# A change to a kernel

A Trainium2 kernel in raw Bass. Each change is traced through the code before it is run; then its result is given, and at the end why.

## The inputs

From the reference program:

~~~python
D_MODEL = 1024
BATCH = 1
SEQ = 1024
DEPTH = 2
DEC_BATCH = 8
DEC_SEQ = 4
PAST_LEN = 8192
PAGE_SIZE = 128
N_EVEN = (DEPTH + 1) // 2
N_ODD = DEPTH // 2
GLA_HEADS = 4
GLA_V_WIDTH = D_MODEL // 2
GLA_DV = GLA_V_WIDTH // GLA_HEADS
GLA_DK = GLA_DV // 2
GLA_K_WIDTH = GLA_HEADS * GLA_DK
GLA_RANK = 16
GLA_TAU = 16.0
GLA_CHUNK = 16
S5_WIDTH = D_MODEL - GLA_V_WIDTH
S5_GROUP = 16
S5_GROUPS = S5_WIDTH // S5_GROUP
S5_STATE = 64
LRU_WIDTH = D_MODEL
LRU_BLOCKS = 8
LRU_BLOCK = LRU_WIDTH // LRU_BLOCKS
LRU_C = 8.0
CONV_WIDTH = 4
D_FF = 4 * D_MODEL
NORM_EPS = 1e-6
EVEN_IN_WIDTH = 2 * GLA_K_WIDTH + 2 * GLA_V_WIDTH + GLA_RANK + S5_WIDTH
kernel_name = 'hybrid_gla_s5_rglru_step'
~~~

The reference program's inputs, by name, type and shape:

~~~text
x_prompt: float32 [1, 1024, 1024]
x_sample: float32 [8, 4, 1024]
state_gla: float32 [1, 8, 4, 64, 128]
state_s5_re: float32 [1, 8, 32, 64]
state_s5_im: float32 [1, 8, 32, 64]
state_lru: float32 [1, 8, 1024]
state_conv: float32 [1, 8, 3, 1024]
norm_mix_even: float32 [1, 1024]
w_in_even: float32 [1, 1024, 2064]
gla_w_a2: float32 [1, 16, 256]
gla_b_a2: float32 [1, 256]
gla_norm: float32 [1, 512]
s5_a_re: float32 [1, 32, 64]
s5_a_im: float32 [1, 32, 64]
s5_log_dt: float32 [1, 32]
s5_b_re: float32 [1, 32, 64, 16]
s5_b_im: float32 [1, 32, 64, 16]
s5_c_re: float32 [1, 32, 16, 64]
s5_c_im: float32 [1, 32, 16, 64]
s5_d: float32 [1, 32, 16]
s5_w_glu: float32 [1, 512, 512]
s5_b_glu: float32 [1, 512]
w_out_even: float32 [1, 1024, 1024]
norm_mix_odd: float32 [1, 1024]
w_in_odd: float32 [1, 1024, 2048]
conv_w: float32 [1, 4, 1024]
conv_b: float32 [1, 1024]
lru_w_r: float32 [1, 8, 128, 128]
lru_b_r: float32 [1, 1024]
lru_w_i: float32 [1, 8, 128, 128]
lru_b_i: float32 [1, 1024]
lru_lam: float32 [1, 1024]
w_out_odd: float32 [1, 1024, 1024]
norm_mlp: float32 [2, 1024]
w_up: float32 [2, 1024, 4096]
w_down: float32 [2, 4096, 1024]
norm_final: float32 [1024]
~~~

## The kernel

This version passes the check below. Parts that the changes do not touch are left out, as marked.

~~~python
from contextlib import ExitStack
import concourse.bass as bass
from concourse import mybir
F32 = mybir.dt.float32
F32R = mybir.dt.float32r
ALU = mybir.AluOpType
ACT = mybir.ActivationFunctionType
P = 128
D = 1024
KT = D // P
SEQ = 1024
NB, NS = 8, 4
T = SEQ + NB * NS
CH = 352
NCH = T // CH
FT = 4 * D // P
# ... lines 17 to 37 left out
        self.eng, self.sem, self.n, self.var, self.per = eng, sem, 0, None, 0
# ... lines 39 to 45 left out
    def link(self, ins):
        self.run(ins)
        self.wait()
    def loop(self, var, per):
        self.var, self.per, self.first = var, per, self.n
# ... lines 51 to 53 left out
def index(names):
    return {name: n for n, name in enumerate(names)}
HG = FT // 2
# ... lines 57 to 68 left out
ORDER = (6, 7, 4, 5, 2, 3, 0, 1)
# ... lines 70 to 81 left out
XW = CH
UNIT = 512
RING, SPARE, NRING = (3, 0, 1), 2, 6
F0, F1 = 1, 0
UP_MARKS, DOWN_MARKS = 11, KT
X_PARTS = 36
STEP_MARKS, STEP_EVS, STEP_UNITS = UP_MARKS + DOWN_MARKS, 6 + KT, 12
AFTER = {"u0": 2, "u1": 3, "u2": 5, "u3": 6, "u4": 7, "u5": 8, "u6": 9, "u7": 11,
         "d0": 13, "d1": 15, "d2": 17, "d3": 19}
LAST_MARK = UP_MARKS + STEP_MARKS * (HG - 1)
LAST_EV = 6 + STEP_EVS * (HG - 1)
LAST_UNIT = 8 + STEP_UNITS * (HG - 1)
X_ORDER = (ORDER, tuple(range(KT)))
X_ROWS = ((4, 5, 6, 7, 2, 3, 0, 1), tuple(range(KT)))
# ... lines 96 to 117 left out
GC = 128
NGC = SEQ // GC
BL = 16
NBL = GC // BL
# ... lines 122 to 125 left out
def trunk_kernel(nc, x_t, w_stream, w_mlp, par_d, par5_d, cst_d, w_a2, w_ri, st_gla, odd_lru, odd_conv,
# ... lines 127 to 133 left out
    with ExitStack() as ctx:
        def sem(name):
            return ctx.enter_context(nc.semaphore(name))
        def sb(stack, name, shape, dt=F32):
            return stack.enter_context(nc.sbuf_tensor(name, shape, dt))
# ... lines 139 to 151 left out
        WR = sb(ctx, "WR", [P, RAW, 1024])
        WH = sb(ctx, "WH", [P, SLOTS, 1024], F32R)
# ... lines 154 to 157 left out
        TT = sb(ctx, "TT", [P, 4, T])
# ... lines 159 to 205 left out
                S = sb(gla, "S", [P, 2, P])
# ... lines 207 to 209 left out
        X = sb(ctx, "X", [P, KT, T])
        RS = sb(ctx, "RS", [P, T])
        with ExitStack() as area:
            HH = sb(area, "HH", [P, 4, T], F32R)
            HL = sb(area, "HL", [P, 4, T], F32R)
# ... lines 215 to 223 left out
        acc = ctx.enter_context(nc.psum_tensor("acc", [P, 2, NCH, 512], F32))
# ... lines 225 to 230 left out
        XS = LA[:, 0, :]
# ... lines 232 to 256 left out
        w_hi, w_ready, v_free = sem("w_hi"), sem("w_ready"), sem("v_free")
# ... lines 258 to 267 left out
        fin_used = sem("fin_used")
        y_ready = sem("y_ready")
        xh_done, xl_done = sem("xh_done"), sem("xl_done")
        mark = [sem("mark0"), sem("mark1")]
        evict = [sem("evict0"), sem("evict1")]
# ... lines 273 to 279 stand in the diff
        ur_done, xa_ready, wo_ready = sem("ur_done"), sem("xa_ready"), sem("wo_ready")
        st_ready, z_done = sem("st_ready"), sem("z_done")
        s5_done, s5_read = sem("s5_done"), sem("s5_read")
        g_silu = sem("g_silu")
        lg_dve, lg_act = sem("lg_dve"), sem("lg_act")
# ... lines 285 to 291 left out
        sm_done, smc_ready, smk_ready = sem("sm_done"), sem("smc_ready"), sem("smk_ready")
# ... lines 293 to 299 left out
        def p_col(name, n):
            return par[:, PAR[name][0] + n:PAR[name][0] + n + 1]
# ... lines 302 to 309 left out
        def cols_of(c):
            return slice(c * CH, (c + 1) * CH)
# ... lines 312 to 314 left out
        def read_wait(eng, name):
            t = ACC[name]
            eng.wait_ge(acc_read[t % 2], t // 2 + 1)
# ... lines 318 to 331 left out
        def xs(layer, name, i, part):
# ... lines 333 to 339 left out
            row = X_ROWS[layer][n // 3]
            return (XH, XL)[part][:, row, n % 3 * XW:(n % 3 + 1) * XW]
        def x_temp(name, i):
            n = 3 * i + ("c3", "c2", "c4").index(name)
            return HB[:, 4 * (n // 6):4 * (n // 6) + 2, :].rearrange("p a b -> p (a b)")[:, n % 6 * XW:(n % 6 + 1) * XW]
        def ring(w, u):
            at = u % NRING % 2 * UNIT
            return w[:, RING[u % NRING // 2], at:at + UNIT]
        W_A11, W_A12 = WR[:, F0, 0:UNIT], WR[:, F0, UNIT:2 * UNIT]
        W_A21, W_A22 = WR[:, F1, 0:UNIT], WR[:, F1, UNIT:2 * UNIT]
        W_SUM = cst[:, :]
# ... lines 351 to 353 left out
        SN = [TT[:, 2, n * XW:(n + 1) * XW] for n in range(3)]
        def down_bank(m):
            return acc[:, (m + 1) % 2, :, 0:CH]
# ... lines 357 to 376 left out
        def _(sp):
# ... lines 378 to 475 left out
            for i, k in enumerate(ORDER):
# ... lines 477 to 481 left out
                sp.dma_start(X[:, k, :], xz_scr[k]).then_inc(x_in[k], 16)
# ... lines 483 to 485 left out
            def load_mlp(layer):
                def load(slot, n, units):
                    sp.wait_ge(u_ready[layer], units)
                    sp.dma_start(WR[:, slot, :], w_mlp[layer, n]).then_inc(raw_in[layer][slot], 16)
                last = STREAM["eo3"] if layer == 0 else STREAM[f"outo{KT - 1}"]
                for slot, tile in ((F0, last - 1), (F1, last)):
                    split_wait(sp, tile)
                    sp.dma_start(WR[:, slot, :], w_mlp[layer, 1 - slot]).then_inc(raw_in[layer][slot], 16)
# ... lines 494 to 506 left out
            sp.wait_ge(u_ready[0], LAST_UNIT + 4)
# ... lines 508 to 520 left out
        def _(pool):
# ... lines 522 to 528 left out
            def weight_sums(layer):
                def s1(raws):
                    pool.wait_ge(raw_in[layer][F1], raws)
                    pool.tensor_tensor(W_SUM, W_A21, W_A22, ALU.add).then_inc(u_sum, 1)
                def s2(units):
                    pool.wait_ge(u_ready[layer], units + 2)
                    pool.tensor_tensor(W_SUM, W_SUM, W_A11, ALU.subtract).then_inc(u_sum, 1)
                def s4(units):
                    pool.wait_ge(u_ready[layer], units + 4)
                    pool.tensor_tensor(W_SUM, W_A12, W_SUM, ALU.subtract).then_inc(u_sum, 1)
                def s3(count):
                    pool.wait_ge(u_sum, count)
                    pool.tensor_tensor(W_A11, W_A11, W_A21, ALU.subtract).then_inc(u_sum, 1)
                def sums(units, earlier, raws, count):
                    pool.wait_ge(u_ready[layer], earlier)
                    s1(raws)
# ... lines 545 to 571 stand in the diff
            weight_sums(0)
            weight_sums(1)
            for m in range(1, KT):
                pool.wait_ge(fin_sq, m + 1)
                if m > 1:
                    pool.wait_ge(fin_add, m - 1)
                total = TT[:, 3, cols_of(0)]
                pool.tensor_tensor(total, total, TT[:, (m - 1) % 3, cols_of(0)], ALU.add).then_inc(fin_add, 1)
        @block.tensor
        def _(pe):
            def mm(out, lhs, rhs, start, stop):
                return pe.matmul(out, lhs, rhs, start=start, stop=stop)
# ... lines 584 to 587 left out
            def product(t, slots, cols, ops, nk=KT, xn=None, ks=None, free=False, beside=None, passes=PASSES):
                ks = ks or range(nk)
                for at, k in enumerate(ks):
                    if xn is not None:
                        pe.wait_ge(xl_done, xn + at + 1)
# ... lines 593 to 721 left out
            def values(tiles, beside=None):
                n = STREAM["v0"]
                for j in tiles:
# ... lines 725 to 727 left out
                    for b in range(3):
# ... lines 729 to 733 left out
                        at = (3 * j + b) * GC
# ... lines 735 to 783 left out
            def gla_front(it):
# ... lines 785 to 794 left out
                for i in range(NBL):
                    at, keys = (c * NBL + i) * 2 * BL, (i + 1) * BL
# ... lines 797 to 844 left out
            def sample_outputs(p):
# ... lines 846 to 849 left out
                for e in range(2):
                    h, at = 2 * p + e, p * 64 + e * 32
# ... lines 852 to 921 left out
            for j in range(2, KT):
# ... lines 923 to 925 left out
                product(t, lambda k: n % SLOTS, lambda k: (j % 2) * 512 + k * P, XOPS, ks=(2, 3, 0, 1) if last else range(4),
                        free=last)
# ... lines 928 to 931 left out
            def mlp(layer, r):
                def segment(out, unit, name, start, stop, chain=False, wait=False):
                    for i in range(4):
                        if wait:
                            pe.wait_ge(xs_ready, X_PARTS * layer + X_COUNT[layer][name, i])
# ... lines 937 to 940 left out
                    last.then_inc(mark[layer], 1)
                def up(u0, units, evs, snaps, first=False):
                    def ready(j):
                        pe.wait_ge(u_ready[layer], units + (j + 1))
                    ready(0)
                    if not first:
                        pe.wait_ge(evict[layer], evs - 1)
                    segment(B_CHAIN, u0, "b11", True, False, True, wait=first)
                    if first:
                        read_wait(pe, "oute6" if layer == 0 else "outo6")
                        read_wait(pe, "oute7" if layer == 0 else "outo7")
                    segment(B_F0, u0, "p1", True, False, wait=first)
                    ready(1)
                    pe.wait_ge(snap, 3 * HG * layer + snaps + 1)
                    segment(B_CHAIN, u0 + 1, "t1", False, False, True, wait=first)
# ... lines 956 to 958 left out
                    segment(B_P24, u0 + 2, "b21", True, True, wait=first)
                    segment(B_F0, u0 + 2, "p2", False, True, wait=first)
                    ready(3)
                    pe.wait_ge(snap, 3 * HG * layer + snaps + 2)
                    segment(B_CHAIN, u0 + 3, "t2", False, False, True, wait=first)
                    ready(4)
                    segment(B_P3, u0 + 4, "b22", True, True, wait=first)
                    ready(5)
                    pe.wait_ge(snap, 3 * HG * layer + snaps + 3)
                    segment(B_CHAIN, u0 + 5, "t3", False, True, True, wait=first)
                    ready(6)
                    if not first:
                        pe.wait_ge(evict[layer], evs)
                    segment(B_F1, u0 + 6, "p1", True, False)
                    ready(7)
                    pe.wait_ge(evict[layer], evs + 1)
                    segment(B_P24, u0 + 7, "n4", True, True, wait=first)
                    segment(B_F1, u0 + 7, "p2", False, True)
# ... lines 977 to 983 stand in the diff
                            pe.wait_ge(u_ready[layer], units + (m // 2 + 1))
                        pe.wait_ge(evict[layer], evs(m))
# ... lines 986 to 992 stand in the diff
                    pe.wait_ge(fin_add, SSQ_N)
                    mm(ms[:, 0, 0:CH], ones[:, :], TT[:, 3, cols_of(0)], True, True).then_inc(sum_done, 1)
                def add_square(q):
                    c, m = q // KT, q % KT
                    pe.wait_ge(fin_sq, q + 1)
                    if q == 2 * KT:
                        pe.wait_ge(sum_read, 10)
                    mm(ms[:, c % 2, 0:CH], ones[:, :], TT[:, m % 4, cols_of(c)], m == 0, m == KT - 1)\
                        .then_inc(sum_done if m == KT - 1 else fin_used, 1)
                def last_down(u0):
                    pe.wait_ge(u_ready[layer], LAST_UNIT + 4)
                    pe.wait_ge(h_ready, FT * layer + FT)
                    for c in range(NCH):
                        for m in range(KT):
                            q = c * KT + m
                            b = q % 6
                            if q in (0, 3):
                                pe.wait_ge(evict[layer], LAST_EV - (q == 0))
                            if q >= 6:
# ... lines 1012 to 1018 stand in the diff
                                first_sum()
                            if q >= KT + 4:
                                add_square(q - 4)
                    for q in range(NCH * KT - 4, NCH * KT):
# ... lines 1023 to 1025 left out
                else:
                    pe.wait_ge(sum_read, 6)
                up(0, 0, 0, 0, True)
                with pe.Fori(0, HG - 1) as i:
                    units, evs = i * STEP_UNITS + 8, i * STEP_EVS + 6
# ... lines 1031 to 1037 stand in the diff
            def gate_of(n, r):
                name = "ri"[r]
                t = ACC[f"{name}{n}"]
                if r == 0:
                    pe.wait_ge(conv_done, n + 1)
                    pe.wait_ge(wri_in[n % 2], 16 * (n // 2 + 1))
                claim(t)
                for c in range(NCH):
                    last = mm(acc[:, t % 2, c, 0:CH], WRI[:, n % 2, r, :], HB[:, n, c * CH:(c + 1) * CH], True, True)
                last.then_inc(acc_done[t % 2], 1)
            pe.wait_ge(evict[0], LAST_EV + KT - 1)
            project("xb0", "xb0", xn=SPLIT["norm2"])
            pe.wait_ge(evict[0], LAST_EV + KT)
# ... lines 1051 to 1069 left out
        G_NORM = ["g_mix_even", "g_mlp0", "g_mix_odd", "g_mlp1", "g_final"]
        @block.scalar
        def _(act):
            def first_hi(k):
                act.wait_ge(x_in[k], 16)
                act.activation(XH[:, k, :], X0[:, k, :], ACT.Identity, scale=p_col(G_NORM[0], k)).then_inc(xh_done, 1)
# ... lines 1076 to 1078 left out
            def first_root():
# ... lines 1080 to 1085 left out
                act.activation(cut(RS0), bank(t), ACT.Ln, bias=few[:, 0:1], scale=1.0 / D).then_inc(acc_read[t % 2], 1)
                read_wait(act, "norm0")
                act.activation(RS0, RS0, ACT.Exp, scale=-0.5).then_inc(rs_done, 1)
                act.wait_ge(col_read, 1)
                act.activation(rs_col[:, 0:NGC], rs_col[:, 0:NGC], ACT.Exp, scale=-0.5)
                act.activation(rs_col[0:32, NGC:NGC + 1], rs_col[0:32, NGC:NGC + 1], ACT.Exp, scale=-0.5).then_inc(col_read, 1)
            def hi(n, loads=0):
# ... lines 1093 to 1096 left out
                act.activation(WH[:, n % SLOTS, :], WR[:, n % RAW, :], ACT.Copy).then_inc(w_hi, 1)
# ... lines 1098 to 1104 left out
            def square(r, i, k):
                if i >= 4:
                    act.wait_ge(ssq_add, SSQ_N * (r - 1) + i - 3)
                act.activation(TT[:, (i - 1) % 3 if i else 3, :], X[:, k, :], ACT.Square).then_inc(sq_done, 1)
            def unit_hi(layer, u, source):
# ... lines 1110 to 1112 left out
                act.activation(out, source, ACT.Copy).then_inc(u_hi[layer], 1)
            def up_hi(layer, j, u, free, raws, sums):
                if free is not None:
                    act.wait_ge(mark[layer], free)
                if j in (0, 2):
                    act.wait_ge(raw_in[layer][F0], raws)
                elif j in (6, 7):
                    act.wait_ge(raw_in[layer][F1], raws)
                else:
                    act.wait_ge(u_sum, 4 * HG * layer + sums + {1: 1, 3: 2, 4: 3, 5: 4}[j])
                unit_hi(layer, u, up_source(j))
            def down_hi(layer, j, u, free, raws):
                act.wait_ge(mark[layer], free)
                for f in (F0, F1):
                    act.wait_ge(raw_in[layer][f], raws)
                unit_hi(layer, u, down_source(j))
            def x_split(r):
                layer = r // 2
                order = X_ORDER[layer]
                def free_row(n):
                    q = n // 3
                    if layer == 0 and q < 4:
                        return
                    if q == KT - 1:
                        done_wait(act, "oute7" if layer == 0 else "outo7")
                    else:
                        act.wait_ge(x_free, q - 3 if layer == 0 else 3 + KT - 1 + q + 1)
                def plain(name, i, k, c):
                    if name != "b11":
                        free_row(X_SLOT[name, i])
                    act.activation(xs(layer, name, i, 0), X[:, k, c * XW:(c + 1) * XW], ACT.Identity, scale=p_col(G_NORM[r], k))\
                       .then_inc(xs_hi, 1)
                def b11(i):
                    plain("b11", i, order[i], 0)
                def t1(i):
                    act.wait_ge(xs_temp, KT * layer + i + 1)
                    act.activation(xs(layer, "t1", i, 0), x_temp("c3", i), ACT.Identity, scale=p_col(G_NORM[r], order[i]))\
# ... lines 1150 to 1155 stand in the diff
                def sum_of(name, i):
                    act.wait_ge(xs_temp, KT * layer + 4 + i + 1)
                    free_row(X_SLOT[name, i])
                    temp = x_temp({"t2": "c2", "t3": "c3"}[name], i)
# ... lines 1160 to 1166 stand in the diff
                act.wait_ge(mark[layer], after)
                act.activation(SN[n], B_CHAIN, ACT.Copy).then_inc(snap, 1)
# ... lines 1169 to 1175 stand in the diff
                else:
                    act.wait_ge(xl_done, SPLIT["mix"] + KT)
                for j in range(KT):
                    read_wait(act, f"oute{j}" if layer == 0 else f"outo{j}")
                    if j < 4:
                        b11(j)
                        if layer == 0:
# ... lines 1183 to 1188 stand in the diff
                        at = 2 * (1, 3, 5).index(j) if layer == 0 else 2 * (j - 4)
                        up_hi(layer, at, at, None, 16, 0)
                        up_hi(layer, at + 1, at + 1, None, 16, 0)
                    if layer == 1 and j == KT - 2:
                        for i in range(4):
                            p1(i)
                        for i in range(3):
                            outer(i)
                        sum_of("t2", 0)
                        sum_of("t2", 1)
                    if layer == 0 and j >= 4:
                        for i in {4: (0,), 5: (1,), 6: (2,), 7: ()}[j]:
                            outer(i)
                        if j == KT - 2:
                            sum_of("t2", 0)
                            sum_of("t2", 1)
                act.wait_ge(ssq_add, SSQ_N * (r - 1) + 6)
                snapshot(layer, 0, 1)
                outer(3)
                sum_of("t2", 2)
                sum_of("t2", 3)
                for i in range(4):
                    b22(i)
                snapshot(layer, 1, 3)
                for i in range(4):
                    sum_of("t3", i)
                up_hi(layer, 6, 6, 2, 16, 0)
                up_hi(layer, 7, 7, 3, 16, 0)
# ... lines 1217 to 1222 stand in the diff
                    act.activation(xs(layer, "n4", i, 0), x_temp("c4", i), ACT.Copy).then_inc(xs_hi, 1)
            def residual(r):
                def x_hi(i, k):
                    act.activation(XH[:, k, :], X[:, k, :], ACT.Identity, scale=p_col(G_NORM[r], k)).then_inc(xh_done, 1)
                for m in range(KT):
                    act.wait_ge(evict[0], LAST_EV + m + 1)
                    if m == 0:
                        act.wait_ge(h_ready, FT)
                    x_hi(m, m)
                    square(r, m, m)
                    if m == 4:
                        act.wait_ge(mark[0], LAST_MARK + 4)
                        hi(POOL_LOADS + 1)
                act.wait_ge(mark[0], LAST_MARK + KT)
# ... lines 1237 to 1243 left out
                act.activation(RS[:, :], RS[:, :], ACT.Exp, scale=-0.5).then_inc(rs_ready, 1)
            def last_norm():
                def root(c):
                    act.wait_ge(sum_done, 9 + c + 1)
                    row = RS[:, cols_of(c)]
                    act.activation(row, ms[:, c % 2, 0:CH], ACT.Ln, bias=few[:, 0:1], scale=1.0 / D).then_inc(sum_read, 1)
                    act.wait_ge(sum_read, 9 + c + 1)
                    act.activation(row, row, ACT.Exp, scale=-0.5).then_inc(rs_ready, 1)
                act.wait_ge(h_ready, FT + FT)
                for c in range(NCH):
                    for m in range(KT):
# ... lines 1255 to 1260 left out
                        row = m % 4 if c else (m - 1) % 3 if m else 3
                        act.activation(TT[:, row, cols_of(c)], X[:, m, cols_of(c)], ACT.Square).then_inc(fin_sq, 1)
# ... lines 1263 to 1265 left out
            def read_ab(q):
                s5_done_wait(act, f"ab{q}t")
                act.activation(WIN[:, :, :, :].rearrange("p r g n -> p r (g n)"), ms[:, :, :], ACT.Copy).then_inc(s5_read, 1)
# ... lines 1269 to 1271 left out
                act.activation(T7[:, :].rearrange("p (c g) -> p g c", g=GQ), ms[:, 0, 0:P].rearrange("p (g c) -> p g c", g=GQ), ACT.Copy).then_inc(s5_read, 1)
# ... lines 1273 to 1279 left out
            def read_cd_back(q):
                flat = VV(q).rearrange("p r q n -> p (r q n)")
                s5_done_wait(act, f"cd{q}b")
                act.activation(flat[:, 6 * YW:8 * YW], ms[:, 0, 0:2 * YW], ACT.Copy).then_inc(s5_read, 1)
# ... lines 1284 to 1286 left out
            def read_ef(q, halves=(0, 1)):
                for half in halves:
# ... lines 1289 to 1291 left out
                    act.activation(G[:, 4 * half * YW:4 * (half + 1) * YW].rearrange("p (j e n) -> p e j n", e=2, n=YW),
                                   ms[:, :, 0:2 * YW].rearrange("p e (j n) -> p e j n", n=YW), ACT.Copy).then_inc(s5_read, 1)
# ... lines 1294 to 1443 left out
            def z_hi(k):
                act.activation(XH[:, k, :], ZS[k], ACT.Copy).then_inc(xh_done, 1)
# ... lines 1446 to 1454 left out
            def read_kt(it):
# ... lines 1456 to 1458 left out
                act.activation(KTR[:, it % 2, :], ms[:, 0, 0:P], ACT.Copy).then_inc(kt_ready, 1)
            for m in range(4):
                t = ACC[f"glu{m}"]
                done_wait(act, f"glu{m}")
                act.activation(bank(t), bank(t), ACT.Sigmoid, bias=p_col("b_glu", m)).then_inc(glu_sig, 1)
                if m == 3:
                    read_kt(0)
                read_wait(act, f"glu{m}")
                act.activation(XH[:, 4 + m, :], ZS[m], ACT.Copy).then_inc(xh_done, 1)
# ... lines 1468 to 1473 left out
            for it in range(2 * NGC):
# ... lines 1475 to 1479 left out
                act.activation(K[:, p, c * GC:(c + 1) * GC], glb[:, GLB[2 + b], GC:2 * GC], ACT.Copy).then_inc(o_read, 1)
# ... lines 1481 to 1492 left out
            act.activation(K[:, :, SEQ:T], four[:, :, 1, :], ACT.Copy).then_inc(so_read, 1)
# ... lines 1494 to 1498 left out
            def head_hi(h):
                act.wait_ge(gg_done, h + 1)
                act.activation(XH[:, h, :], (Q, K)[h % 2][:, h // 2, :], ACT.Copy).then_inc(xh_done, 1)
            for first in (0, 2):
                for h in (first, first + 1):
                    t = ACC[f"head{h}"]
                    done_wait(act, f"head{h}")
                    act.activation(cut(TT[:, h % 2, :]), bank(t), ACT.Ln, bias=few[:, 0:1], scale=1.0 / P)\
                       .then_inc(acc_read[t % 2], 1)
                for h in (first, first + 1):
                    read_wait(act, f"head{h}")
                    act.activation(TT[:, h % 2, :], TT[:, h % 2, :], ACT.Exp, scale=-0.5).then_inc(head_rs, 1)
                if first == 0:
# ... lines 1512 to 1514 left out
            head_hi(2)
            head_hi(3)
            act.wait_ge(ez_done, UNITS)
            hi(STREAM["eo3"])
            def mlp(layer):
# ... lines 1520 to 1529 stand in the diff
                        rounded(u, i * 2 + (u + 1), m)
                    snapshot(layer, 0, m + 1, e)
                    up_hi(layer, 5, 13, m, None, i * 4 + 4)
                    up_hi(layer, 6, 14, m + AFTER["u0"], i * 32 + 32, None)
                    snapshot(layer, 1, m + 3)
                    up_hi(layer, 7, 15, m + AFTER["u1"], i * 32 + 32, None)
                    snapshot(layer, 2, m + 6)
# ... lines 1537 to 1539 left out
                    squared(0, i * 2 + 3)
# ... lines 1541 to 1543 left out
                            up_hi(layer, j, 20 + j, m + AFTER[after], i * 32 + 64, i * 4 + 8)
                        elif j < 4:
                            down_hi(layer, j, 20 + j, m + AFTER[after], i * 32 + 64)
                    following(0, "u6")
                    squared(1, i * 2 + 4)
# ... lines 1549 to 1568 stand in the diff
                act.wait_ge(lam_dve, 1)
                act.activation(spt[:, :], spt[:, :], ACT.Exp).then_inc(act_step, 1)
                act.wait_ge(act_step, 3)
                act.activation(spt[:, :], spt[:, :], ACT.Ln, bias=1.0).then_inc(lam_act, 1)
            def load_ri(n):
                act.dma_start(WRI[:, n % 2, :, :], w_ri[n]).then_inc(wri_in[n % 2], 16)
# ... lines 1575 to 1582 left out
            def decays_of(n):
# ... lines 1584 to 1588 left out
                read_wait(act, f"r{n}")
                if n:
                    act.wait_ge(states_done, n)
                act.activation(TT[:, 3, :], TT[:, 0, :], ACT.Tanh, scale=sp4[:, n:n + 1]).then_inc(gates_done, 1)
                act.activation(TT[:, 2, :], TT[:, 0, :], ACT.Exp, scale=sp8[:, n:n + 1]).then_inc(gates_done, 1)
                act.wait_ge(gates_done, 3 * n + 1)
                act.activation(TT[:, 3, :], TT[:, 3, :], ACT.Sqrt).then_inc(gates_done, 1)
            def inputs_of(n):
                t = ACC[f"i{n}"]
                done_wait(act, f"i{n}")
                act.activation(cut(TT[:, 1, :]), bank(t), ACT.Sigmoid, bias=p_col("b_i", n)).then_inc(acc_read[t % 2], 1)
            def gelu_gate(m):
                read_wait(act, f"gate{m}")
                act.activation(TT[:, 0, :], TT[:, 0, :], ACT.Gelu_apprx_tanh).then_inc(gelu_done, 1)
            def mix_hi(k):
                act.wait_ge(hb_ready, k + 1)
                act.activation(XH[:, k, :], HB[:, k, :], ACT.Copy).then_inc(xh_done, 1)
            for n in range(2):
                read_wait(act, f"xb{n}")
                hi(STREAM[f"xb{n}"] + SLOTS)
            act.wait_ge(lam_dve, 2)
            for n in range(KT - 1):
# ... lines 1611 to 1617 left out
                if n < KT - 2:
                    read_wait(act, f"xb{n + 2}")
# ... lines 1620 to 1630 left out
            read_wait(act, f"r{n}")
            act.activation(TT[:, 3, :], XP[:, 0:T], ACT.Tanh, scale=sp4[:, n:n + 1]).then_inc(gates_done, 1)
            free_hi(0)
            act.activation(TT[:, 2, :], XP[:, 0:T], ACT.Exp, scale=sp8[:, n:n + 1]).then_inc(gates_done, 1)
# ... lines 1635 to 1650 left out
        def _(dve):
            step = Chain(dve, dve_step)
            link = step.link
            def tt(out, a, b, op):
                return dve.tensor_tensor(out, a, b, op)
# ... lines 1656 to 1816 left out
            def build_angles(q):
# ... lines 1818 to 1822 left out
                count = over(c_("count").unsqueeze(1), shape)
# ... lines 1824 to 2051 left out
            def z_add(u):
                bank = z_bank(u)
                row = XS[:, cols_of(u % 3)]
# ... lines 2055 to 2086 left out
            dve.wait_ge(sm_done, 1)
# ... lines 2088 to 2090 left out
            for p in range(2):
                tt(KX[0:32, p, 0:NB * P].rearrange("p (s n) -> p s n", s=NB),
                   over(ms[0:32, 0, p * P:(p + 1) * P].unsqueeze(1), [32, NB, P]),
                   over(c_("bmask")[0:32, :].unsqueeze(2), [32, NB, P]), ALU.mult).then_inc(smk_ready, 1)
# ... lines 2095 to 2107 left out
            def head_gate(h):
# ... lines 2109 to 2111 left out
                stt(o, o, p_col("g_head", h), TT[:, 2 + h % 2, :], ALU.mult, ALU.mult).then_inc(head_g, 1)
# ... lines 2113 to 2138 left out
            def add_to_residual(m, t, per5=0, before=None):
                dve.wait_ge(acc_done[t % 2], per5 + (t // 2 + 1))
                if before is not None:
                    dve.wait_ge(acc_read[t % 2], before)
                tt(cut(X[:, m, :]), cut(X[:, m, :]), bank(t), ALU.add).then_inc(acc_read[t % 2], 1)
# ... lines 2144 to 2148 left out
            def unit_lo(layer, u, count, source):
                dve.wait_ge(u_hi[layer], count)
                out, high = ring(WL, u), ring(WH, u).bitcast(F32)
                if len(source.shape) == 3:
                    out, high = (x.rearrange("p (f c) -> p f c", f=2) for x in (out, high))
# ... lines 2154 to 2159 stand in the diff
                def lo(name, i, source, gain=None):
                    dve.wait_ge(xs_hi, X_PARTS * layer + X_COUNT[layer][name, i])
                    out, high = xs(layer, name, i, 1), xs(layer, name, i, 0).bitcast(F32)
                    if gain is None:
                        ins = tt(out, source, high, ALU.subtract)
                    else:
                        ins = stt(out, source, gain, high, ALU.mult, ALU.subtract)
                    ins.then_inc(xs_ready, 1)
                def x(i, c):
                    return X[:, order[i], c * XW:(c + 1) * XW]
                def g(i):
# ... lines 2171 to 2177 stand in the diff
                def b11(i):
                    lo("b11", i, x(i, 0), g(i))
                def p1(i):
                    lo("p1", i, x(i, 2), g(i))
                def t1(i):
                    lo("t1", i, x_temp("c3", i), g(i))
                def outer(i):
                    lo("b21", i, x(i + 4, 0), g(i + 4))
                    lo("p2", i, x(i + 4, 2), g(i + 4))
                def sum_of(name, i):
                    lo(name, i, x_temp({"t2": "c2", "t3": "c3", "n4": "c4"}[name], i))
                def b22(i):
                    lo("b22", i, x(i + 4, 1), g(i + 4))
                return b11, p1, t1, temps, outer, sum_of, b22
            def residual_mlp(r):
                layer = r // 2
                order = X_ORDER[layer]
                b11, p1, t1, temps, outer, sum_of, b22 = x_rests(r)
                if layer == 0:
                    dve.wait_ge(s_out, 16)
                    dve.wait_ge(ss_out, 32)
                for j in range(KT):
                    name = f"oute{j}" if layer == 0 else f"outo{j}"
                    if layer == 0:
# ... lines 2202 to 2222 stand in the diff
                        for i in range(3):
                            outer(i)
                    if layer == 0 and 4 <= j < KT - 1:
                        outer(j - 4)
                sum_of("t2", 0)
                sum_of("t2", 1)
                outer(3)
                sum_of("t2", 2)
                sum_of("t2", 3)
                for i in range(4):
                    b22(i)
                for i in range(4):
                    sum_of("t3", i)
            def residual(r):
                def x_lo(i):
                    dve.wait_ge(xh_done, SPLIT[f"norm{r}"] + i + 1)
                    stt(XL[:, i, :], X[:, i, :], p_col(G_NORM[r], i), XH[:, i, :].bitcast(F32), ALU.mult, ALU.subtract)\
                        .then_inc(xl_done, 1)
                dve.wait_ge(evict[0], LAST_EV)
                for m in range(KT):
                    dve.wait_ge(mark[0], LAST_MARK + m + 1)
                    tt(cut(X[:, m, :]), cut(X[:, m, :]), down_bank(m), ALU.add).then_inc(evict[0], 1)
# ... lines 2245 to 2255 left out
            def mlp(layer):
                s0, s1, s2 = SN
                t0, t1 = TT[:, 0, :], TT[:, 1, :]
# ... lines 2259 to 2262 left out
                def c11(m, e, n):
                    dve.wait_ge(snap, 3 * HG * layer + n + 1)
                    dve.wait_ge(mark[layer], m + 4)
                    tt(t0[:, chunk[0]], s0, B_P24, ALU.add).then_inc(evict[layer], 1)
                def f0(m):
                    dve.wait_ge(mark[layer], m + 5)
                    relu(t0[:, chunk[2]], B_F0, chunk[2]).then_inc(evict[layer], 1)
                def c12(m, e, n):
                    dve.wait_ge(snap, 3 * HG * layer + n + 3)
                    dve.wait_ge(mark[layer], m + 7)
                    tt(t0[:, chunk[1]], s2, B_P3, ALU.add).then_inc(evict[layer], 1)
                    dve.wait_ge(evict[layer], e + 3)
                    relu(t0[:, 0:2 * XW], t0[:, 0:2 * XW], slice(0, 2 * XW)).then_inc(t_ready, 1)
                def p5(n):
                    dve.wait_ge(snap, 3 * HG * layer + n + 2)
                    link(tt(s1, s1, s0, ALU.subtract))
                def c22(m):
                    dve.wait_ge(mark[layer], m + 8)
                    tt(t1[:, chunk[0]], B_CHAIN, s1, ALU.subtract)
                    relu(t1[:, chunk[1]], B_CHAIN, chunk[1]).then_inc(evict[layer], 1)
                def c21(m, e):
                    dve.wait_ge(mark[layer], m + 10)
                    dve.wait_ge(evict[layer], e + 4)
                    tt(t1[:, chunk[0]], t1[:, chunk[0]], B_P24, ALU.add).then_inc(evict[layer], 1)
                def f1(m, e):
                    dve.wait_ge(mark[layer], m + 11)
# ... lines 2289 to 2297 stand in the diff
                    for x in range(2):
                        hidden_lo(x, i * 2 + (x + 1))
                    up_lo(layer, 6, 14, u + 7)
                    up_lo(layer, 7, 15, u + 8)
                    dve.wait_ge(h_ready, FT * layer + (i * 2 + 2))
# ... lines 2303 to 2313 left out
                    def following(j):
                        if not last:
                            up_lo(layer, j, 20 + j, u + (13 + j))
                        elif j < 4:
                            unit_lo(layer, 20 + j, u + (13 + j), down_source(j))
                    def add(k):
                        dve.wait_ge(mark[layer], m + (UP_MARKS + k + 1))
                        tt(cut(X[:, k, :]), cut(X[:, k, :]), down_bank(k), ALU.add).then_inc(evict[layer], 1)
                    add(0)
                    following(0)
                    add(1)
                    following(1)
                    add(2)
                    following(2)
# ... lines 2328 to 2334 stand in the diff
                up_lo(layer, 6, 6, 7)
                up_lo(layer, 7, 7, 8)
                dve.wait_ge(ssq_add, SSQ_N * r)
                c11(0, 0, 0)
                dve.wait_ge(rs_ready, 1 + 2 * layer)
                f0(0)
                for i in range(4):
                    x_rests(r)[5]("n4", i)
                up_lo(layer, 0, 8, 9)
                up_lo(layer, 1, 9, 10)
                c12(0, 0, 0)
# ... lines 2346 to 2362 stand in the diff
                def scale(c, k):
                    row = X[:, k, cols_of(c)]
                    stt(row, row, p_col("g_final", k), RS[:, cols_of(c)], ALU.mult, ALU.mult).then_inc(y_ready, 1)
                dve.wait_ge(evict[1], LAST_EV)
                for c in range(NCH):
                    for m in range(KT):
# ... lines 2369 to 2371 left out
                        tt(X[:, m, cols_of(c)], X[:, m, cols_of(c)], acc[:, 1 - b // 3, b % 3, 0:CH], ALU.add)\
                            .then_inc(fin_read, 1)
                        if c and m >= 4:
                            dve.wait_ge(rs_ready, 3 + c)
                            scale(c - 1, 2 * m - 8)
                            scale(c - 1, 2 * m - 7)
# ... lines 2378 to 2380 left out
            def lam():
                link(dve.tensor_scalar(spt[:, :], par[:, PAR["lam"][0]:PAR["lam"][1]], 0.0, None, ALU.min))
                stt(spt[:, :], spt[:, :], 2.0, par[:, PAR["lam"][0]:PAR["lam"][1]], ALU.mult, ALU.subtract).then_inc(lam_dve, 1)
# ... lines 2384 to 2394 left out
            def take_xb(n):
# ... lines 2396 to 2404 left out
                read_wait(dve, f"xb{n}")
# ... lines 2406 to 2420 left out
            def recur(n):
                dve.wait_ge(gates_done, 3 * n + 3)
                link(stt(TT[:, 3, :], TT[:, 2, :], 1.0, TT[:, 3, :], ALU.add, ALU.mult))
                read_wait(dve, f"i{n}")
# ... lines 2425 to 2482 left out
def tiles(w, m):
    k = w.shape[0] // P
    return w.reshape(k, P, m, P).transpose(2, 1, 0, 3).reshape(m, P, k * P)
def kernel(**inputs):
# ... lines 2487 to 2500 left out
    def mlp_tiles(layer):
        up = tiles(x["w_up"][layer], FT)
        up = up.reshape(FT, P, KT, P)[:, :, list(X_ORDER[layer])].reshape(FT, P, KT * P)
        down = x["w_down"][layer].reshape(FT, P, D)
        order = [up[0:4]]
# ... lines 2506 to 2572 left out
~~~

## The check

Each version is built for the chip and then run in the instruction-level simulator with its race detector on. The run must end, and the outputs must be finite and agree with the reference within bounds. A version can fail by a data race, a semaphore race, a deadlock, NaN or inf, wrong values, a read of memory that it has not written, or a refusal by the build. The simulator fills memory that was never written with NaN and refuses most reads of bytes that still belong to an earlier tile. The race detector takes semaphore waits and drains, with what follows from them, as order. Queue order serves between TensorE's matmuls and transposes, except in the row-tile case below; on another engine it does not order a compute instruction's write after an earlier compute instruction's read, whatever the distance. It also counts as data races, when nothing orders them, two engines on one PSUM bank and 32-partition quadrant, reads included; two matmuls from different row tiles of one tiling mode into one bank and quadrant; and two Pool instructions in which different Q7 cores both read or both write the same 16 partitions, the cores being counted from each operand's start partition. A wait on an engine's compute instruction covers its earlier compute instructions. Most reads of SBUF or PSUM bytes last written under another tensor's name are refused, padding included.

## Change 1, to the kernel above

~~~diff
--- before.py
+++ after.py
@@ -273,7 +273,7 @@
         snap, u_sum = sem("snap"), sem("u_sum")
         raw_in = [[sem("raw_in00"), sem("raw_in01")], [sem("raw_in10"), sem("raw_in11")]]
         u_hi, u_ready = [sem("u_hi0"), sem("u_hi1")], [sem("u_ready0"), sem("u_ready1")]
-        xs_temp, xs_hi, xs_ready = sem("xs_temp"), sem("xs_hi"), sem("xs_ready")
+        xs_scaled, xs_temp, xs_hi, xs_ready = sem("xs_scaled"), sem("xs_temp"), sem("xs_hi"), sem("xs_ready")
         t_ready, h_sq, h_hi, h_ready = sem("t_ready"), sem("h_sq"), sem("h_hi"), sem("h_ready")
         prep_act, prep_dve, const_ready = sem("prep_act"), sem("prep_dve"), sem("const_ready")
         angle_ready, pt_ready = sem("angle_ready"), sem("pt_ready")
@@ -545,27 +545,7 @@
                     s2(units)
                     s4(units)
                     s3(count)
-                def first(r):
-                    at = (1, 3, 5) if layer == 0 else (4, 5, 6)
-                    for j in range(KT - 1):
-                        if j < 4:
-                            k = X_ORDER[layer][j]
-                            read_wait(pool, f"oute{j}" if layer == 0 else f"outo{j}")
-                            pool.tensor_tensor(x_temp("c3", j), X[:, k, XW:2 * XW], X[:, k, 0:XW], ALU.subtract)\
-                                .then_inc(xs_temp, 1)
-                        if j == at[0]:
-                            s1(16)
-                        if j == at[1]:
-                            s2(0)
-                        if j == at[2]:
-                            s4(0)
-                            s3(4 * HG * layer + 3)
-                if layer == 0:
-                    pool.wait_ge(smk_ready, 2)
-                    pool.wait_ge(sm_done, 1)
-                else:
-                    pool.wait_ge(u_ready[0], LAST_UNIT + 4)
-                first(2 * layer + 1)
+                pool.wait_ge(u_sum, 4 * HG * layer + 4)
                 sums(8, 8, 32, 4 * HG * layer + 7)
                 with pool.Fori(0, HG - 2) as i:
                     sums(i * STEP_UNITS + 20, i * STEP_UNITS + 20, i * 32 + 64, i * 4 + (4 * HG * layer + 11))
@@ -977,7 +957,7 @@
                 def down_weight(w, u0, m, k):
                     at = (1 - k) * 2 * P + m % 2 * P
                     return ring(w, u0 + m // 2)[:, at:at + P]
-                def down(u0, units, evs, hiddens):
+                def down(u0, units, evs, hiddens, row=0):
                     pe.wait_ge(h_ready, FT * layer + hiddens)
                     for m in range(KT):
                         if m % 2 == 0:
@@ -986,7 +966,7 @@
                         for k in range(2):
                             for c in range(NCH):
                                 for i, (w, h) in enumerate(((WH, HH), (WH, HL), (WL, HH))):
-                                    last = mm(down_bank(m)[:, c, :], down_weight(w, u0, m, k), h[:, k, cols_of(c)],
+                                    last = mm(down_bank(m)[:, c, :], down_weight(w, u0, m, k), h[:, row + k, cols_of(c)],
                                               k == 0 and i == 0, k == 1 and i == 2)
                         last.then_inc(mark[layer], 1)
                 def first_sum():
@@ -1012,7 +992,7 @@
                                 pe.wait_ge(fin_read, q - 5)
                             for k in range(2):
                                 for i, (w, h) in enumerate(((WH, HH), (WH, HL), (WL, HH))):
-                                    last = mm(acc[:, 1 - b // 3, b % 3, 0:CH], down_weight(w, u0, m, k), h[:, k, cols_of(c)],
+                                    last = mm(acc[:, 1 - b // 3, b % 3, 0:CH], down_weight(w, u0, m, k), h[:, 2 + k, cols_of(c)],
                                               k == 0 and i == 0, k == 1 and i == 2)
                             last.then_inc(fin_done, 1)
                             if q == KT + 3:
@@ -1031,7 +1011,7 @@
                     up(8, units, evs, i * 3 + 3)
                     down(16, units + 8, lambda m: evs + (3 if m == 0 else 6 if m == 1 else 5 + m), i * 2 + 2)
                 if layer == 0:
-                    down(LAST_UNIT, LAST_UNIT, lambda m: LAST_EV + (-1 if m == 0 else 0 if m == 1 else m - 1), FT)
+                    down(LAST_UNIT, LAST_UNIT, lambda m: LAST_EV + (-1 if m == 0 else 0 if m == 1 else m - 1), FT, 2)
                 else:
                     last_down(LAST_UNIT)
             mlp(0, 1)
@@ -1150,6 +1130,9 @@
                        .then_inc(xs_hi, 1)
                 def p1(i):
                     plain("p1", i, order[i], 2)
+                def scaled(i):
+                    act.activation(x_temp("c4", i), X[:, order[i], XW:2 * XW], ACT.Identity, scale=p_col(G_NORM[r], order[i]))\
+                       .then_inc(xs_scaled, 1)
                 def outer(i):
                     plain("b21", i, order[i + 4], 0)
                     plain("p2", i, order[i + 4], 2)
@@ -1160,7 +1143,7 @@
                     act.activation(xs(layer, name, i, 0), temp, ACT.Copy).then_inc(xs_hi, 1)
                 def b22(i):
                     plain("b22", i, order[i + 4], 1)
-                return b11, p1, t1, outer, sum_of, b22
+                return b11, p1, t1, scaled, outer, sum_of, b22
             def snapshot(layer, n, after, free=None):
                 if free is not None:
                     act.wait_ge(evict[layer], free)
@@ -1169,7 +1152,7 @@
             def residual_mlp(r):
                 layer = r // 2
                 order = X_ORDER[layer]
-                b11, p1, t1, outer, sum_of, b22 = x_split(r)
+                b11, p1, t1, scaled, outer, sum_of, b22 = x_split(r)
                 if layer == 0:
                     act.wait_ge(s_out, 16)
                     act.wait_ge(ss_out, 32)
@@ -1183,6 +1166,8 @@
                             p1(j)
                         t1(j)
                     square(r, j, order[j])
+                    if j < 4:
+                        scaled(j)
                     if layer == 1 and j < 4:
                         hi(STREAM[f"outo{j}"] + SLOTS)
                     if j in ((1, 3, 5) if layer == 0 else (4, 5, 6)):
@@ -1217,6 +1202,7 @@
                 for i, (b, (_, lo, up)) in enumerate(zip(B_NORM, NSUM)):
                     act.wait_ge(sum_done, 3 * (r - 1) + i + 1)
                     act.activation(RS[:, lo:up], b[:, 0:up - lo], ACT.Ln, bias=few[:, 0:1], scale=1.0 / D).then_inc(sum_read, 1)
+                snapshot(layer, 2, 6)
                 act.wait_ge(sum_read, 3 * r)
                 act.activation(RS[:, :], RS[:, :], ACT.Exp, scale=-0.5).then_inc(rs_ready, 1)
                 for i in range(4):
@@ -1520,10 +1506,10 @@
                 def squared(u, tiles):
                     act.wait_ge(t_ready, FT * layer + tiles)
                     act.activation(TT[:, u, :], TT[:, u, :], ACT.Square).then_inc(h_sq, 1)
-                def rounded(u, tiles, free):
+                def rounded(u, tiles, free, row=0):
                     act.wait_ge(mark[layer], free)
                     act.wait_ge(h_sq, FT * layer + tiles)
-                    act.activation(HH[:, u, :], TT[:, u, :], ACT.Copy).then_inc(h_hi, 1)
+                    act.activation(HH[:, row + u, :], TT[:, u, :], ACT.Copy).then_inc(h_hi, 1)
                 def step(i, last=False):
                     m, e = i * STEP_MARKS + UP_MARKS, i * STEP_EVS + 6
                     for u in range(2):
@@ -1549,20 +1535,20 @@
                     following(1, "u7")
                     following(2, "d0")
                     following(3, "d1")
+                    if last:
+                        for u in range(2):
+                            rounded(u, FT - 1 + u, m + UP_MARKS, 2)
                     following(4, "d2")
-                snapshot(layer, 2, 6)
                 up_hi(layer, 0, 8, AFTER["u2"], 32, None)
                 up_hi(layer, 1, 9, AFTER["u3"], None, 4)
                 up_hi(layer, 2, 10, AFTER["u4"], 32, None)
                 squared(0, 1)
-                squared(1, 2)
                 up_hi(layer, 3, 11, AFTER["u5"], None, 4)
                 up_hi(layer, 4, 12, AFTER["u6"], None, 4)
+                squared(1, 2)
                 with act.Fori(0, HG - 2) as i:
                     step(i)
                 step(HG - 2, True)
-                for u in range(2):
-                    rounded(u, FT - 1 + u, LAST_MARK)
                 if layer == 0:
                     hi(POOL_LOADS)
             def lam():
@@ -2154,6 +2140,12 @@
                 tt(out, source, high, ALU.subtract).then_inc(u_ready[layer], 1)
             def up_lo(layer, j, u, units):
                 unit_lo(layer, u, units, up_source(j))
+            def up_sum(layer, j, raws=None):
+                if j == 1:
+                    dve.wait_ge(raw_in[layer][F1], raws)
+                out, a, b, op = {1: (W_SUM, W_A21, W_A22, ALU.add), 3: (W_SUM, W_SUM, W_A11, ALU.subtract),
+                                 4: (W_SUM, W_A12, W_SUM, ALU.subtract), 5: (W_A11, W_A11, W_A21, ALU.subtract)}[j]
+                tt(out, a, b, op).then_inc(u_sum, 1)
             def x_rests(r):
                 layer = r // 2
                 order = X_ORDER[layer]
@@ -2171,7 +2163,7 @@
                     return p_col(G_NORM[r], order[i])
                 def temps(i):
                     c3, c2, c4 = (x_temp(name, i) for name in ("c3", "c2", "c4"))
-                    link(dve.tensor_scalar(c4, x(i, 1), g(i), None, ALU.mult))
+                    dve.wait_ge(xs_scaled, 4 * layer + i + 1)
                     link(stt(c3, x(i + 4, 1), g(i + 4), c4, ALU.mult, ALU.subtract))
                     link(stt(c2, x(i, 0), g(i), c3, ALU.mult, ALU.add))
                     stt(c4, x(i + 4, 0), g(i + 4), c2, ALU.mult, ALU.subtract).then_inc(xs_temp, 1)
@@ -2202,21 +2194,31 @@
                         dve.wait_ge(x_in[order[j]], 32)
                     add_to_residual(order[j], ACC[name])
                     read_wait(dve, name)
+                    at = None
+                    if j in ((1, 3, 5) if layer == 0 else (4, 5, 6)):
+                        at = 2 * (1, 3, 5).index(j) if layer == 0 else 2 * (j - 4)
+                    if at in (0, 2):
+                        up_sum(layer, at + 1, 16)
+                    if at == 4:
+                        up_sum(layer, 4)
                     if j < 4:
+                        tt(x_temp("c3", j), X[:, order[j], XW:2 * XW], X[:, order[j], 0:XW], ALU.subtract).then_inc(xs_temp, 1)
                         b11(j)
                         if layer == 0:
                             p1(j)
                         t1(j)
                     else:
                         temps(j - 4)
+                    if at is not None:
+                        up_lo(layer, at, at, at + 1)
+                        if at == 4:
+                            up_sum(layer, 5)
                     if j:
                         sum_square(r, j)
+                    if at is not None:
+                        up_lo(layer, at + 1, at + 1, at + 2)
                     if layer == 1 and j < 4:
                         lo_w(STREAM[f"outo{j}"] + SLOTS)
-                    if j in ((1, 3, 5) if layer == 0 else (4, 5, 6)):
-                        at = 2 * (1, 3, 5).index(j) if layer == 0 else 2 * (j - 4)
-                        up_lo(layer, at, at, at + 1)
-                        up_lo(layer, at + 1, at + 1, at + 2)
                     if layer == 1 and j == KT - 2:
                         for i in range(4):
                             p1(i)
@@ -2289,9 +2291,9 @@
                     relu(t1[:, chunk[2]], B_F1, chunk[2]).then_inc(evict[layer], 1)
                     dve.wait_ge(evict[layer], e + 6)
                     relu(t1[:, chunk[0]], t1[:, chunk[0]], chunk[0]).then_inc(t_ready, 1)
-                def hidden_lo(u, count):
+                def hidden_lo(u, count, row=0):
                     dve.wait_ge(h_hi, FT * layer + count)
-                    tt(HL[:, u, :], TT[:, u, :], HH[:, u, :].bitcast(F32), ALU.subtract).then_inc(h_ready, 1)
+                    tt(HL[:, row + u, :], TT[:, u, :], HH[:, row + u, :].bitcast(F32), ALU.subtract).then_inc(h_ready, 1)
                 def turn(i, last=False):
                     m, e, n, u = i * STEP_MARKS + UP_MARKS, i * STEP_EVS + 6, i * 3 + 3, i * STEP_UNITS + 8
                     up_lo(layer, 5, 13, u + 6)
@@ -2328,7 +2330,11 @@
                     add(3)
                     following(3)
                     add(4)
+                    if last:
+                        hidden_lo(0, FT - 1, 2)
                     add(5)
+                    if last:
+                        hidden_lo(1, FT, 2)
                     following(4)
                     add(6)
                     add(7)
@@ -2346,17 +2352,15 @@
                 up_lo(layer, 2, 10, 11)
                 p5(0)
                 c22(0)
+                up_lo(layer, 3, 11, 12)
                 c21(0, 0)
                 f1(0, 0)
-                up_lo(layer, 3, 11, 12)
                 up_lo(layer, 4, 12, 13)
                 with dve.Fori(0, HG - 2) as i:
                     step.loop(i, 1)
                     turn(i)
                 step.end(HG - 2)
                 turn(HG - 2, True)
-                for x in range(2):
-                    hidden_lo(x, FT - 1 + x)
                 if layer == 0:
                     lo_w(POOL_LOADS)
             def last_norm():
~~~

### Trace

1. Hunks in order.
- New semaphore `xs_scaled`.
- Pool loses `first` and its waits on `smk_ready`, `sm_done`, `u_ready[0]`, and gains a `u_sum` wait.
- PE `down` takes `row`; the final downs of both layers read H rows 2 and 3.
- ScalarE gains `scaled`, writing `x_temp("c4")`. It is called for j<4.
- `snapshot(layer, 2, 6)` moves ahead of the RS Exp.
- `rounded` takes a row. The last pair moves into the last `step`, waiting for m+11.
- `squared(1, 2)` moves after `up_hi` 4.
- VectorE gains `up_sum` (W_SUM, W_A11) and the c3 difference. `temps` swaps a linked multiply for a wait on `xs_scaled`, and `up_lo` moves.
- `hidden_lo` takes a row and moves between the adds. `up_lo` 11 moves before `c21`.

2. `xs_scaled` counts. ScalarE increments it four times per layer, and `temps(i)` waits `4 * layer + i + 1`: 1..4, then 5..8. ScalarE is the only incrementer. `scaled(j)` reads X after `read_wait(act, ...)`, so the VectorE add has landed. Its operands are SBUF with a pointer scale, which is legal.

3. Bytes of x_temp. n runs 0..11, six slots of 352 per two rows of 1056. c4 takes n = 2, 5, 8, 11; c3 takes 0, 3, 6, 9. They are disjoint. Earlier HB readers in layer 1: ScalarE waits `xl_done` at `SPLIT["mix"] + KT`, so the rests of the mix have been read. In layer 0 it waits on both `s_out` and `ss_out`, and on `oute{j}`. The lines that fill HB before that are left out.

4. Does dropping the linked multiply open a write-after-read? `t1(0)` on VectorE reads c3 at j=0; `temps(0)` writes c3 at j=4. The dropped link used to cover this. At j=4, however, `add_to_residual` increments `acc_read` and `read_wait(dve, name)` waits on that very VectorE instruction, which covers all earlier ones. ScalarE's read of c3 is covered because `lo("t1")` waited on `xs_hi`. The final c4 write follows a linked c3 and a linked c2, so the read of the scaled value is over.

5. c3 differences now on VectorE. ScalarE `t1(i)` waits `xs_temp` at `KT*layer+i+1`. VectorE gives 1..4 here and 5..8 in `temps`, or 9..16 for layer 1, all on one engine. VectorE `t1` reads c3 after `xs_hi`, itself after `xs_temp`, so its own write is ordered.

6. `up_sum`, layer 0.
- j=1: waits `raw_in` F1 16, writes W_SUM, `u_sum` 1.
- ScalarE `up_hi` 1 wants 1.
- j=3: W_SUM − W_A11, `u_sum` 2. The earlier VectorE write and the `up_lo` 1 read are covered by the j=3 `read_wait`. ScalarE's read is covered by `u_hi`. The W_A11 load is covered by ScalarE's F0 wait, then `u_hi`.
- j=5: W_A12 − W_SUM, `u_sum` 3. `up_lo` 3 was at j=3, so it is covered.
- After `up_lo` 4, W_A11 is rewritten and `u_sum` reaches 4. Its reader at j=3 is covered by the j=5 wait.

ScalarE `up_hi` 5 wants 4 and follows `up_hi` 4, which wants only 3, so there is no cycle. Layer 1 uses j = 4, 5, 6, and each j has its own `read_wait`.

7. W_SUM is `cst`. Pool had waited on `smk_ready` and `sm_done` before overwriting it. The `bmask` reads are VectorE's own and are covered by its later `read_wait`. `dve.wait_ge(sm_done, 1)` stands earlier in VectorE's stream. In layer 1, the last layer-0 W_SUM readers are ScalarE (via `u_hi`) and VectorE. Pool's writes are ordered through `u_sum`, ScalarE and `u_hi`.

8. Pool counts. It waits for `u_sum` 4, then `sums(8, 8, 32, 7)` gives 5, 6, 7, waits 7, then 8. HG is 16: 4 + 4 + 14·4 = 64, so layer 1 starts at 64 and its wait is 68. VectorE's first layer-1 increment follows the ScalarE wait for 64, so no semaphore wait can be met by the wrong increment. Pool's first W_SUM write waits `u_ready` 8, past unit 4's readers.

9. Could VectorE block on F1 too soon? The load needs the split of `eo3`, or of `outo7`. In layer 1, `lo_w(STREAM["outo3"] + SLOTS)` precedes j=4. In layer 0 the old `up_lo` 1 at j=1 already required this load, and nothing between feeds the split. Closed.

10. Moved snapshot. `mark` 6 is `t2`. PE reaches it with `u_ready` 4, snap 2 and the t2 pieces, all issued before this point. RS and `evict` are not among the printed waits; PE lines 956-958 are left out. SN[2] lies in TT row 2, whose last square was consumed at `ssq_add` 6, awaited before snapshot 0. The order of the snaps is unchanged.

11. `squared(1,2)` and `up_lo` 11. ScalarE `up_hi` 12 needs `u_sum` 7, which needs `u_ready` 12, which is `up_lo` 11. That now precedes `c21` and needs only `u_hi` 12. ScalarE reaches it after `squared(0,1)`, fed by `c12`, already issued. `up_lo` 12 follows `f1`, which waits on mark 11; PE gets there after `c11` and unit 7. No cycle. `c21` still waits `evict` e+4.

12. H rows 2 and 3. In the last step i=14, m=277. ScalarE waits `mark` 288, the end of the last up. If pieces of xs live in these rows (the lines of `xs` are partly left out), their last PE read is no later than `mark` 288, because down reads only H. PE still reads rows 0 and 1 for marks 289..296, which are disjoint. `h_sq` waits are 31 and 32; `squared` for both precede it. HL rows 2 and 3 are written after `h_hi` 31 and 32, so after that mark too. HH[row] is written and read with the same `row`.

13. Waits around that. ScalarE passes `d1` at mark 292; VectorE adds 4 and 5 need marks 293 and 294, which PE reaches on 30 hiddens. `h_ready` then grows to 32. PE's final `down(..., FT, 2)` waits for 32, and `last_down` with `2 + k` waits for `FT * layer + FT`, which is 64 in layer 1. Later TT squares wait `h_ready`, so `hidden_lo`'s reads are finished. A middle trip keeps rows 0 and 1 and its old counts.

14. Weighing. No printed line shows a fault. The riskiest access is the early write of HH/HL rows 2 and 3, closed by `act.wait_ge(mark[layer], free)` with 288. Next is the unlinked c3 write in `temps`, closed by `read_wait(dve, name)`. The remaining doubt lies in left-out aliases. The forecast is a pass.

Verdict before the run: it passes the check (chance of passing: 83 in 100).

### Result

The version failed with a data race.

~~~text
RaceCondition: Single-core race (core 0)
WRITE(WH) without proper synchronization with prior op READ(WH) which is PE instruction #6630, but this WRITE is only synchronized with PE instructions through #6613.
Prior Instruction I-3907 :  PE Matmult out=[dt.float32@acc_set+2560:[[3072, 128], [1, 352]]] in=[dt.float32r@HL_set+1760:[[4224, 128], [1, 352]], dt.float32r@WH_set+3072:[[4096, 128], [1, 128]]] start_tensor_calc=False stop_tensor_calc=False tile_size=(128, 128) tile_position=(0, 0) 
Current Instruction I-7533 : ACT Activation wait:S[w_in1]>=16 out=[dt.float32r@WH_set+3072:[[4096, 128], [1, 1024]]] in=[dt.float32@WR_set+1024:[[2048, 128], [1, 1024]], 0, 1, 0] func=ActivationFunctionType.Copy  update:S[w_hi]++1
~~~

## Why change 1 failed

Another version passed the same check. Against the failing version:

~~~diff
--- before.py
+++ after.py
@@ -1550,6 +1550,7 @@
                     step(i)
                 step(HG - 2, True)
                 if layer == 0:
+                    act.wait_ge(mark[0], LAST_MARK)
                     hi(POOL_LOADS)
             def lam():
                 act.wait_ge(lam_dve, 1)
~~~

In ScalarE's `mlp`, change 1 removes the closing `rounded(u, FT - 1 + u, LAST_MARK)` calls, whose wait was for mark 11 + 19·15 = 296. The moved calls wait `m + UP_MARKS` = 277 + 11 = 288. ScalarE's highest wait is now `following(3, "d1")`: 277 + 15 = 292, since `following(4, "d2")` does nothing when `last`. Then `hi(POOL_LOADS)` writes WH; the message shows only its wait on `w_in1`.

Mark 292 ends m=3 of the down pass of trip 14. For m=4 its unit is 18 by ring position; 18 % 6 = 0, so `RING[0]` is slot 3, WH+3072. The reported read has HL+1760 (row 1, chunk 2) and acc+2560, which is k=1, c=2, i=1. That is the 17th of m=4's 18 matmuls, and 6613 + 17 = 6630. So 6613 is m=3's last matmul. Unit 19, for m=6 and 7, is the other half of slot 3 (19 % 6 = 1, again `RING[0]`), and the write covers all 1024 columns, so slot 3 is free only after m=7, mark 296.

The repair's `act.wait_ge(mark[0], LAST_MARK)` cures it: 296 covers the reads of units 18 and 19. The final down uses units 188 to 191, in slots 0 and 1. The rule is the message's: a write needs synchronization with an earlier read. The Trainium skill's architecture overview says engines run in parallel and unsynced access to one memory is a real hazard, so a chip may be harmed (not run).

The trace in hindsight. No step visited `hi(POOL_LOADS)`, which stands as context directly below the removed loop. Step 1 recorded the pair as moved to a wait for m+11, but did not record that the wait for `LAST_MARK` was lost. Step 12 checked the new 288 only for rows of HH and HL. Step 13 even noted that ScalarE passes `d1` at 292 and that PE still had marks 293 onward to reach, yet asked nothing about the WH slots those downs read. It was silently assumed that the old wait served only the rounding.

The printed `hi` body writes `WH[:, n % SLOTS, :]`, and `ring` with `RING = (3, 0, 1)` puts the units for m=4 to 7 in slot 3. That was enough to see that a WH write after 292 needed a bound. VectorE's matching `lo_w(POOL_LOADS)` comes after `add(7)`, which still waits for 296. Step 14's claim that no printed line shows a fault was therefore false.

To carry over. When a block that carries a wait is moved earlier or given a smaller count, list what follows its old place on that engine and recompute the highest count still awaited there against the last reader of each buffer written next, here a shared weight slot.
